# A change to a kernel

A Trainium2 kernel in Tile. Each change is traced through the code before it is run; then its result is given, and at the end why.

## The inputs

From the reference program:

~~~python
D_MODEL = 1024
BATCH = 1
SEQ = 256
DEPTH = 2
MIX_WIDTH = D_MODEL
NSA_WIDTH = MIX_WIDTH // 2
MLSTM_WIDTH = MIX_WIDTH - NSA_WIDTH
NSA_HEADS = 8
NSA_KV_HEADS = 2
NSA_HEAD_DIM = NSA_WIDTH // NSA_HEADS
NSA_BRANCHES = 3
CMP_LEN = 32
CMP_STRIDE = 16
CMP_HIDDEN = 128
SEL_BLOCK = 64
SEL_TOP = 16
WINDOW = 512
Q_BLOCK = 128
FORCE_BONUS = 1e4
NEG_INF = -1e30
MLSTM_HEADS = 4
MLSTM_HEAD_DIM = MLSTM_WIDTH // MLSTM_HEADS
MLSTM_CHUNK = 64
CONV_WIDTH = 4
D_FF = 2816
N_EXPERTS = 8
TOP_K = 2
D_FF_EXPERT = 3584
MOE_BLOCK = 256
EPS = 1e-6
N_DENSE_LAYERS = (DEPTH + 1) // 2
N_MOE_LAYERS = DEPTH // 2
NSA_KV_COLS = 2 * NSA_BRANCHES * NSA_KV_HEADS * NSA_HEAD_DIM
IN_SIZES = (NSA_WIDTH, NSA_KV_COLS, NSA_HEADS * NSA_BRANCHES, 2 * MLSTM_WIDTH, MLSTM_WIDTH, MLSTM_WIDTH, MLSTM_HEADS, MLSTM_HEADS)
IN_COLS = sum(IN_SIZES)
kernel_name = 'hybrid_nsa_mlstm_moe_block'
~~~

The reference program's inputs, by name, type and shape:

~~~text
x: float32 [1, 256, 1024]
c: float32 [1, 1024]
ada_w: float32 [2, 1024, 6144]
ada_b: float32 [2, 6144]
norm_mix_g: float32 [2, 1024]
norm_ffn_g: float32 [2, 1024]
w_in: float32 [2, 1024, 3360]
b_in: float32 [2, 3360]
cmp_pe: float32 [2, 2, 32, 64]
cmp_w1: float32 [2, 2, 2048, 128]
cmp_w2: float32 [2, 2, 128, 64]
conv_w: float32 [2, 4, 1024]
conv_b: float32 [2, 1024]
mlstm_norm_g: float32 [2, 512]
w_out: float32 [2, 1024, 1024]
ffn_w_gate: float32 [1, 1024, 2816]
ffn_w_up: float32 [1, 1024, 2816]
ffn_w_down: float32 [1, 2816, 1024]
router_w: float32 [1, 1024, 8]
moe_w_gate: float32 [1, 8, 1024, 3584]
moe_w_up: float32 [1, 8, 1024, 3584]
moe_w_down: float32 [1, 8, 3584, 1024]
final_norm_g: float32 [1024]
~~~

## The kernel

This version passes the check below. Parts that the changes do not touch are left out, as marked.

~~~python
from contextlib import ExitStack
import numpy as np
import concourse.bass as bass
import concourse.tile as tile
from concourse import mybir
from concourse._compat import with_exitstack
FT = mybir.dt.float32
FR = mybir.dt.float32r
I32 = mybir.dt.int32
U32 = mybir.dt.uint32
AF = mybir.ActivationFunctionType
OP = mybir.AluOpType
# ... lines 13 to 17 left out
KC = 8
# ... lines 19 to 31 left out
def block_kernel(ctx, tc, x, cols, rows, ada_w, w_in, cmp_w1, cmp_w2, w_out,
# ... lines 33 to 35 left out
    con = ctx.enter_context(tc.tile_pool(name="con", bufs=1))
    wp = ctx.enter_context(tc.tile_pool(name="wp", bufs=1))
    sm = ctx.enter_context(tc.tile_pool(name="sm", bufs=2))
    pp = ctx.enter_context(tc.tile_pool(name="pp", bufs=1, space=PSUM))
    def bank(tag, bufs):
        return pp.tile([128, 512], FT, name=tag, tag=tag, bufs=bufs)
# ... lines 42 to 45 left out
    def tbank():
        return bank("tr", 2)
# ... lines 48 to 63 left out
    mcp = mcs.enter_context(tc.tile_pool(name="mcp", bufs=1))
    sp = mcs.enter_context(tc.tile_pool(name="st", bufs=2))
# ... lines 66 to 80 left out
    def bias_rows():
        with tc.tile_pool(name="ini0", bufs=1) as ini:
# ... lines 83 to 94 left out
    def constants():
        gp.iota(iota_f, pattern=[[1, 128]], base=1, channel_multiplier=0,
                allow_small_or_imprecise_dtypes=True)
        with tc.tile_pool(name="ini", bufs=1) as ini:
# ... lines 99 to 135 left out
    def raw_tile(a, n):
        w = wp.tile([128, 2048], FT, name="wraw", tag="wraw", bufs=6)
# ... lines 138 to 142 left out
    class Parts:
        def __init__(self, v, a, n, where=None):
            self.v, self.a, self.n = v, a, n
            self.pool, self.tag, self.bufs = where or (wp, "w", 3)
        def new(self, name):
            w = self.pool.tile([128, 2048], FR, name=name, tag=name + self.tag, bufs=self.bufs)
# ... lines 149 to 157 left out
        def both(self):
            return self.hi().lo()
# ... lines 160 to 165 left out
    def ada(l, i, row=None, tag="acc", on_pe=None):
        box = {}
        def tile_step(k2):
            if k2 == 0:
                box["acc"] = con.tile([128, D], FT, name="acc", tag=tag, bufs=1)
# ... lines 171 to 185 left out
        def close():
            if row is None:
                box["ps"] = [tbank(), tbank()]
# ... lines 189 to 192 left out
            box["ps"] = [tbank(), tbank()]
# ... lines 194 to 197 left out
        def end():
# ... lines 199 to 201 left out
            g[l, i] = con.tile([128, D], FT, name="grow", tag="grow", bufs=1)
# ... lines 203 to 216 left out
    def row_of(dst, cols_, whole=None):
# ... lines 218 to 227 left out
        def total():
            for n in range(2):
                ps = tbank()
# ... lines 231 to 236 left out
    class Join:
        def __init__(self, xn, sink=None, add=None, gate=None):
            self.xn, self.sink, self.add, self.gate, self.pool = xn, sink, add, gate, None
# ... lines 240 to 248 left out
        def add_part(self, t, n):
            if self.add:
                sl = slice(n * 512, (n + 1) * 512)
                tmp = self.pool.tile([128, 512], FT, name=f"sg{n}") if self.pool else \
                    sp.tile([128, 512], FT, name="tmp")
                dve.tensor_tensor(tmp, self.add[t][n], self.gate[:, sl], op=OP.mult)
# ... lines 255 to 265 left out
        def turn(self, t, banks=None):
            self.pt = []
            for c4 in range(2):
                pt = banks[c4]() if banks else tbank()
                for c in range(4):
                    k = 4 * c4 + c
                    pe.transpose(pt[:, c * 128:(c + 1) * 128], self.xn[t][:, k * 128:(k + 1) * 128], ident)
                self.pt.append(pt)
            return self.pt
# ... lines 275 to 315 left out
    def mixer(l, hh, hl, mx, first, follow, side, between, after, early_turn):
        bcol = lambda i: col(l, C_BT + i, 1)
        make = mixer_parts(l)[2:] + follow
        ws = list(first)
# ... lines 320 to 338 left out
        en = mx.tile([128, 2, 4], FT, name="en")
# ... lines 340 to 347 left out
        def unit(p, half, ts=(0, 1)):
            g, kq = p // 2, p % 2
            c0, n, kind = GROUPS[g]
            w = ws[p]
# ... lines 352 to 390 left out
        def gates_b():
            lf = st["lf"]
            ps = tbank()
# ... lines 394 to 398 left out
        def decays(h2):
            ps = tbank()
# ... lines 401 to 435 left out
        def evac_conv():
            st["xq"] = []
            for b, ps in enumerate(blocks()):
                xq = mx.tile([128, S + 3], FT, name="xq", bufs=4)
# ... lines 440 to 463 left out
        def squeeze(i):
            ps = tbank()
# ... lines 466 to 471 left out
        def squeezed():
            ps = tbank()
# ... lines 474 to 476 left out
            for i in range(2):
# ... lines 478 to 485 left out
                st["hid", i] = hx, he, hs
        def spread_a(i):
            hx, he, hs = st["hid", i]
            dve.scalar_tensor_tensor(hs[:, :, 0:15], he, 1.0, hx, op0=OP.add, op1=OP.mult)
            if i:
                st["rep"] = sp.tile([128, 2, 4, 16], FT, name="rep", bufs=1)
                dve.tensor_copy(st["rep"], hs[:, :, None, :].to_broadcast([128, 2, 4, 16]))
        def spread_b(i):
            hx, he, hs = st["hid", i]
            ps2 = tbank()
# ... lines 496 to 503 left out
            vr = sp.tile([128, 64], FT, name="vr", bufs=1)
# ... lines 505 to 508 left out
        def pooled_a():
            ps = tbank()
# ... lines 511 to 527 left out
        def pooled_c():
            ps = tbank()
# ... lines 530 to 548 left out
        def peaks(i):
            j = i // 2
            mxv = sp.tile([128, 2, 2], FT, name="mxv")
            sbs = [mx.tile([128, 384], FT, name="sb", bufs=4) for s in range(2)]
# ... lines 553 to 579 left out
        def turn(i):
            sbs, _ = st["sb", i]
            pa, pb = tbank(), tbank()
            for t in range(2):
                for s in range(2):
                    pe.transpose(pa[:, s * 256 + t * 128:s * 256 + (t + 1) * 128],
                                 sbs[s][:, 128 * t:128 * t + 128], ident)
            for s in range(2):
                pe.transpose(pb[:, s * 128:(s + 1) * 128], sbs[s][:, 256:384], ident)
            st["pt", i] = pa, pb
# ... lines 590 to 629 left out
        def flip(hd):
            ps = tbank()
            for o in range(3):
                pe.transpose(ps[:, o * 128:(o + 1) * 128], dm[hd][:, o * 128:(o + 1) * 128], ident)
            stt = mx.tile([128, 384], FT, name="sb", bufs=4)
# ... lines 635 to 645 left out
        def denom():
            dve.tensor_tensor(en, ga, mt, op=OP.add)
            act.activation(en, en, AF.Exp, scale=-1.0)
            dve.scalar_tensor_tensor(rs, rs, -1.0, rs, op0=OP.mult, op1=OP.max)
            dve.tensor_tensor(rs, rs, en, op=OP.max)
# ... lines 651 to 664 left out
        def heads_turn():
            st["y"].append([mx.tile([128, 4, S], FR, name="ym", tag=tag) for tag in ("vm", "om")])
            st["hp"] = []
            for h2 in range(2):
                pv = tbank().rearrange("p (h s) -> p h s", h=2)
# ... lines 670 to 682 left out
        def out_unit(k2, ts):
            yh, yl = st["y"][k2 // 2]
            w = ws[NU + k2]
# ... lines 686 to 711 left out
        for p in range(NU):
# ... lines 713 to 716 left out
            ws.append(make.pop(0)())
            i, im = p - 4, p - 5
            if p == 2:
                ws[3].lo()
# ... lines 721 to 725 left out
            if 0 <= im < 8:
                turn(im)
# ... lines 728 to 758 left out
            if p not in (0, 2):
                ws[p + 1].lo()
            ws[p + 2].hi()
# ... lines 762 to 784 left out
        def piece(p):
            ws.append(make.pop(0)())
# ... lines 787 to 791 left out
        ws[p + 1].lo()
        heads(0)
        heads(1)
        ws[p + 2].hi()
# ... lines 796 to 798 left out
        ws[p + 3].hi()
        ws[p + 2].lo()
        if early_turn:
# ... lines 802 to 804 left out
            ws[p + 3].lo()
# ... lines 806 to 812 left out
            ws[p + 4].hi()
            out_unit(2, (1,))
            ws[p + 4].lo()
            join.turn(0)
            ws[p + 5].hi()
            out_unit(3, (1,))
            join.hand(0, alone=True)
        else:
# ... lines 821 to 824 left out
            ws[p + 3].lo()
            out_unit(2, (0,))
            piece(p + 2)
            ws[p + 4].hi()
# ... lines 829 to 833 left out
            ws[p + 5].hi()
            out_unit(3, (1,))
        return join, ws[NU + 4:]
# ... lines 837 to 843 left out
    def dense_ffn(hh, hl, pool, first, follow, side, between, after):
        nch = FF0 // 256
        ys = [[ybank(0), ybank(1)], [sbank(), sbank()]]
        sg, us, ds = [None] * 2, {}, {}
# ... lines 848 to 856 left out
        def gu_out(t, ps):
            sg[t] = pool.tile([128, 256], FT, name="sg", bufs=4)
            act.activation(sg[t], ps[:, 0:256], AF.Silu)
            dve.tensor_tensor(sg[t], sg[t], ps[:, 256:512], op=OP.mult)
# ... lines 861 to 866 left out
        def ahead(c):
            if c == 0:
                p0 = gu_mm(0)
                between()
                gu_out(0, p0)
                a0 = next_part(1, 0).both()
            else:
                a0 = next_part(c + 1, 0).both()
                p0 = gu_mm(0)
                gu_out(0, p0)
# ... lines 877 to 879 left out
            gu_out(1, p1)
# ... lines 881 to 884 left out
            st["g"] = [a0, next_part(c + 1, 1).both()]
        def turn(c):
            for t in range(2):
                ps = tbank()
                for b in range(2):
                    pe.transpose(ps[:, b * 128:(b + 1) * 128], sg[t][:, b * 128:(b + 1) * 128], ident)
                us[c, t] = pool.tile([128, 2, 256], FR, name="us", bufs=4)
                act.copy(us[c, t][:, 0], ps[:, 0:256])
                dve.tensor_tensor(us[c, t][:, 1], ps[:, 0:256], us[c, t][:, 0].bitcast(FT), op=OP.subtract)
        def down_part(c):
            ds[c] = Parts(load(rows_of(ffn_d[0], c * 256, 2, 0, D), 2, D), 2, D, (pool, "d", 2)).both()
# ... lines 896 to 904 left out
        for c in range(nch):
            turn(c)
# ... lines 907 to 940 left out
    def route(mp, join, hT, pre):
# ... lines 942 to 954 left out
        join.turn(0)
# ... lines 956 to 961 left out
        join.turn(1)
# ... lines 963 to 965 left out
        v8 = mp.tile([128, 2, 8], FT, name="v8")
        i8 = mp.tile([128, 2, 8], U32, name="i8")
# ... lines 968 to 971 left out
        idf = mp.tile([128, 2, 8], FT, name="idf")
        dve.tensor_scalar(idf, i8, 1.0, None, op0=OP.add)
        four = [128, 2, 2, NE]
        oh = mp.tile(four, FT, name="oh")
        dve.tensor_tensor(oh, iota_f[:, None, None, 0:8].to_broadcast(four),
                          idf[:, :, 0:2, None].to_broadcast(four), op=OP.is_equal)
        routed = mp.tile([128, 2, NE], FT, name="routed")
# ... lines 979 to 985 left out
        ew = mp.tile([128, 2, 2], FT, name="ew")
        sw = mp.tile([128, 2], FT, name="sw")
# ... lines 988 to 991 left out
        total = mp.tile([128, NE], FT, name="total")
# ... lines 993 to 1011 left out
    def moe_gu(e, c, kq):
        gu_count[0] += 1
        where = (hold["pool"], "x", 1) if gu_count[0] % 4 == 0 else None
        return Parts(load_gu(moe_g[0, e], moe_u[0, e], c, kq), 4, 512, where)
    def moe_d1(e, c, where=None):
        return Parts(load(rows_of(moe_d[0, e], c * 256, 2, 0, D), 2, D), 2, D, where or (hold["pool"], "d", 1))
    def moe(mp, pre, h2, pos, comb, cnt, twice, shares):
        g2r = mp.tile([128, D], FT, name="g2r")
        gs = [bank(f"g{i}", 1) for i in range(2)]
        sgs = [mp.tile([128, 512], FT, name=f"sg{i}") for i in range(2)]
        uss = [mp.tile([128, 2, 2, 128], FR, name=f"us{i}") for i in range(2)]
        oht = mp.tile([128, 2, 128], FT, name="oht")
        wohs = [mp.tile([128, 2, 128], FT, name=f"woh{i}") for i in range(2)] + [oht]
        sels = [mp.tile([128, 128], FT, name=f"sel{i}") for i in range(3)]
        wts = [mp.tile([128, S], FT, name=f"wt{i}") for i in range(3)]
        io = mp.tile([128, 128], FT, name="io")
        engs = [EN.PE, EN.Activation, EN.DVE]
        nch = FFE // 256
        xs = [mp.tile([128, KC, 2, 128], FR, name="x0", tag="x0"),
              con.tile([128, KC, 2, 128], FR, name="x2", tag="hl"),
              mp.tile([128, KC, 2, 128], FR, name="x1", tag="x1")]
        class Slots:
            def __init__(self, e, blk):
                self.e, self.blk = e, blk
                at = 2 if blk else e % 2
                self.x, self.sel, self.wt, self.woh = xs[at], sels[at], wts[at], wohs[at]
                self.g, self.sg, self.us = gs[blk], sgs[blk], uss[blk]
            def begin(self):
                if self.blk:
                    self.yo = con.tile([128, D], FT, name="yo", tag=("grow", "xn0")[self.e % 2])
                elif self.e % 2:
                    self.ys = [sbank(), sbank()]
                else:
                    self.ys = [ybank(0), ybank(1)]
            def line(self):
                e, blk = self.e, self.blk
                dve.scalar_tensor_tensor(io, up64, twice[:, blk, e:e + 1], iota_f, op0=OP.mult, op1=OP.add)
                if not blk:
                    return pos[:, :, e]
                pb = sm.tile([128, 2], FT, name="pb")
                dve.tensor_scalar(pb, pos[:, :, e], -128.0, None, op0=OP.add)
                return pb
            def places(self):
                pb = self.line()
                for t in range(2):
                    dve.tensor_scalar(oht[:, t], io, pb[:, t:t + 1], None, op0=OP.is_equal)
            def sums(self):
                pr = sm.tile([128, 1], FT, name="pr")
                dve.scalar_tensor_tensor(pr, prow[:, 1:2], twice[:, self.blk, self.e:self.e + 1], prow[:, 0:1],
                                         op0=OP.mult, op1=OP.add)
                dve.tensor_scalar(self.sel, io, pr, None, op0=OP.is_equal)
            def weighted(self):
                pb = self.line()
                for t in range(2):
                    dve.tensor_scalar(self.woh[:, t], io, pb[:, t:t + 1], comb[:, t, self.e:self.e + 1],
                                      op0=OP.is_equal, op1=OP.mult)
            def gather_mm(self, c4):
                pv = tbank().rearrange("p (c s) -> p c s", c=4)
                for c in range(4):
                    k = slice((4 * c4 + c) * 128, (4 * c4 + c + 1) * 128)
                    for t in range(2):
                        pe.matmul(pv[:, c], h2[:, t, k], oht[:, t], start=t == 0, stop=t == 1)
                return pv
            def gather_out(self, c4, pv):
                sl = slice(4 * c4, 4 * c4 + 4)
                act.copy(self.x[:, sl, 0], pv)
                dve.tensor_tensor(self.x[:, sl, 1], pv, self.x[:, sl, 0].bitcast(FT), op=OP.subtract)
            def weights(self):
                ps = tbank()
                for t in range(2):
                    pe.transpose(ps[:, t * 128:(t + 1) * 128], self.woh[:, t], ident)
                act.copy(self.wt, ps[:, :S])
            def gather(self):
                self.places()
                self.sums()
                pvs = [self.gather_mm(c4) for c4 in range(2)]
                for c4 in range(2):
                    self.gather_out(c4, pvs[c4])
            def gu_mm(self, half, ws):
                for kc in range(KC):
                    w = ws[kc // 4]
                    wh, wl = w.wh[:, kc % 4], w.wl[:, kc % 4]
                    x = self.x[:, kc]
                    if half:
                        xm = x.rearrange("p z s -> p (z s)")[:, 64:192]
                        pe.matmul(self.g, xm, wh, start=kc == 0, stop=False)
                        pe.matmul(self.g, xm, wl, start=False, stop=kc == KC - 1)
                    else:
                        mm3(self.g, x[:, 0], x[:, 1], wh, wl, kc == 0, kc == KC - 1)
            def gu_out(self):
                act.copy(self.sg, self.g)
            def turn(self):
                self.tp = tbank()
                for b in range(4):
                    sl = slice(b * 128, (b + 1) * 128)
                    pe.matmul(self.tp[:, sl], self.sg[:, sl], self.sel, start=True, stop=True)
            def gate(self):
                self.hid = mp.tile([128, 256], FT, name="hid", bufs=1)
                act.activation(self.hid, self.tp[:, 0:256], AF.Silu)
                dve.tensor_tensor(self.hid, self.hid, self.tp[:, 256:512], op=OP.mult)
            def parts(self):
                hv = self.hid.rearrange("p (b s) -> p b s", b=2)
                act.copy(self.us[:, :, 0], hv)
                dve.tensor_tensor(self.us[:, :, 1], hv, self.us[:, :, 0].bitcast(FT), op=OP.subtract)
            def down_mm(self, half, wd, first, last):
                wh, wl = wd.wh, wd.wl
                for b in range(2):
                    u = self.us[:, b]
                    for i in range(2):
                        nn = slice(i * 512, (i + 1) * 512)
                        f, l = first and b == 0, last and b == 1
                        if half:
                            um = u.rearrange("p z s -> p (z s)")[:, 64:192]
                            pe.matmul(self.ys[i], um, wh[:, b, nn], start=f, stop=False)
                            pe.matmul(self.ys[i], um, wl[:, b, nn], start=False, stop=l)
                        else:
                            mm3(self.ys[i], u[:, 0], u[:, 1], wh[:, b, nn], wl[:, b, nn], f, l)
            def collect(self, first):
                for n in range(2):
                    nn = slice(n * 512, (n + 1) * 512)
                    if first:
                        dve.tensor_copy(self.yo[:, nn], self.ys[n])
                    else:
                        dve.tensor_tensor(self.yo[:, nn], self.yo[:, nn], self.ys[n], op=OP.add)
            def take(self):
                if not self.blk:
                    self.yo = con.tile([128, D], FT, name="yo", tag="acc")
                for n in range(2):
                    nn = slice(n * 512, (n + 1) * 512)
                    dve.tensor_tensor(self.yo[:, nn], self.yo[:, nn] if self.blk else self.ys[n], g2r[:, nn], op=OP.mult)
            def scatter_mm(self, t, n):
                ps = tbank()
                pe.matmul(ps, self.wt[:, t * 128:(t + 1) * 128], self.yo[:, n * 512:(n + 1) * 512],
                          start=True, stop=True)
                return ps
            def scatter_add(self, t, n, ps):
                nn = slice(n * 512, (n + 1) * 512)
                dve.tensor_tensor(xt[:, t, nn], xt[:, t, nn], ps, op=OP.add)
            def piece(self, q):
                self.scatter_add(q // 2, q % 2, self.scatter_mm(q // 2, q % 2))
        n_of, first_of, second_of, both_of = {}, {}, {}, {}
        def count(i, most=S):
            return nc.values_load(cnt[0:1, i:i + 1], engines=engs, min_val=0, max_val=most)
        def begin(p):
            for e in (2 * p, 2 * p + 1):
                n_of[e] = count(e)
                first_of.setdefault(e, Slots(e, 0))
                second_of[e] = Slots(e, 1)
            both_of[p] = count(NE + p)
        def on_pe(n, at, body):
            with tc.If(n > at) as cmp:
                body(False)
            with cmp.Else():
                body(True)
        def up(e, ws):
            n, s0, s1 = n_of[e], first_of[e], second_of[e]
            with tc.If(n > 64) as cmp:
                s0.gu_mm(False, ws)
                with tc.If(n > 128):
                    on_pe(n, 192, lambda half: s1.gu_mm(half, ws))
            with cmp.Else():
                s0.gu_mm(True, ws)
        def down(e, c, wd):
            n, s0, s1 = n_of[e], first_of[e], second_of[e]
            with tc.If(n > 64) as cmp:
                s0.down_mm(False, wd, c == 0, c == nch - 1)
                with tc.If(n > 128):
                    s1.ys = [tbank(), tbank()]
                    on_pe(n, 192, lambda half: s1.down_mm(half, wd, True, True))
                    s1.collect(c == 0)
            with cmp.Else():
                s0.down_mm(True, wd, c == 0, c == nch - 1)
        def late(e):
            s1 = second_of[e]
            with tc.If(n_of[e] > 128):
                s1.weighted()
                s1.weights()
                s1.take()
                for q in range(4):
                    s1.piece(q)
        ws = pre[0:2]
        first = first_of[0] = Slots(0, 0)
        first.places()
        pv = first.gather_mm(0)
        pre[1].lo()
        pre[3].hi()
        first.gather_out(0, pv)
        pv = first.gather_mm(1)
        pre[2].lo()
        shares()
        first.sums()
        first.weighted()
        first.gather_out(1, pv)
        pre[3].lo()
        begin(0)
        with tc.If(n_of[0] > 128):
            second_of[0].gather()
        up(0, ws)
        first_of[1].places()
        pre[4].both()
        seq = [(2 * p + i, c) for p in range(NE // 2) for c in range(nch) for i in range(2)]
        pieces, takes, gathers, seconds, lates, ready, prepare = {}, {}, {}, {}, {}, {}, {}
        for p in range(NE // 2):
            k = 2 * nch * p
            a, b = 2 * p, 2 * p + 1
            end = k + 2 * nch
            gathers[k - 2 if p else -1] = a
            gathers[k - 1 if p else 0] = b
            prepare[k - 3] = a
            prepare[k - 2 if p else -1] = b
            ready[k - 1 if p else -1] = a
            ready[k if p else 0] = b
            seconds[k - 1] = a
            seconds[k] = b
            takes[end - 1] = a
            takes[end + 1] = b
            if p + 1 < NE // 2:
                lates[end], lates[end + 1] = a, b
                spots = [(a, end - 1), (a, end - 1), (a, end), (a, end),
                         (b, end + 1), (b, end + 2), (b, end + 3), (b, end + 4)]
            else:
                spots = [(a, end - 1)] * 4
            for q, (e, at) in enumerate(spots):
                pieces.setdefault(at, []).append((e, q % 4))
        for k, (e, c) in enumerate(seq):
            more = k + 1 < len(seq)
            en, cn = seq[k + 1] if more else (None, None)
            n, s0, s1 = n_of[e], first_of[e], second_of[e]
# ... lines 1240 to 1256 stand in the diff
                ws[1] = moe_gu(en, cn, 1).both()
# ... lines 1258 to 1279 stand in the diff
                if cn == 0:
                    with tc.If(n_of[en] > 128):
                        second_of[en].gather()
                up(en, ws)
            down(e, c, wd)
            if k == 12:
                for f in row_of(g2r, adc[:, 1, G2], "acc"):
                    f()
            if k in ready:
                r = first_of[ready[k]]
                r.line()
                r.sums()
                r.weighted()
            if c == nch - 3 and e % 2 and e + 1 < NE:
                begin(e // 2 + 1)
            if k in prepare:
                first_of[prepare[k]].places()
        fg = raw_tile(1, D)[:, 0]
        for f in row_of(fg, ct[:, C_FIN:C_FIN + 8], "acc"):
            f()
        last = NE - 1
        late(last - 1)
        late(last)
        s0.take()
        xn = con.tile([128, 2, D], FT, name="xn", tag="hh")
        fin = [Final(t, fg, xn) for t in range(2)]
        for t in range(2):
            for n in range(2):
                s0.scatter_add(t, n, s0.scatter_mm(t, n))
                fin[t].total(n)
            if t == 0:
                fin[0].scale()
        fin[0].give()
        fin[1].scale()
        fin[1].give()
    hold = {}
    def spread_over(mods, tiles, close, end):
        side = {}
        for m, mod in enumerate(mods):
            steps = ada(*mod, tag=("acc", "xn0")[m % 2])
            at = tiles[4 * m:4 * m + 4]
            for f, q in zip(steps, at + [close(at[3]), end(at[3])]):
                side.setdefault(q, []).append(f)
        return side
    def before(q):
        return q + 1, "mid"
    def joiner(gate, mod=None):
        def make(add):
            join = Join([con.tile([128, D], FT, name="xn", tag=tag) for tag in ("xn0", "acc")], None, add, g[gate])
            if mod:
                join.h = h_tiles()
                join.sink = to_h(*mod, *join.h)
            return join
        return make
    def rest(join):
        return lambda: (join.turn(1), join.hand(1))
    def pairs(f, *a):
        return [lambda kq=kq: f(*a, kq) for kq in range(2)]
    order = tc.manual_schedule(engines={EN.PE, EN.Activation, EN.DVE})
    order.__enter__()
    constants()
    for k, f in enumerate(ada(0, SC1)):
        f()
        if k == 2:
            bias_rows()
    nc.sync.dma_start(xt, x.rearrange("(t p) d -> p t d", p=128))
    hh, hl = h_tiles()
    with tc.tile_pool(name="n0", bufs=1) as n0:
        j0 = Join([n0.tile([128, D], FT, name=f"xn{t}") for t in range(2)], to_h(0, SH1, SC1, hh, hl))
        for t in range(2):
            j0.norm(t)
        turned = [j0.turn(0, [lambda: ybank(0), lambda: ybank(1)]), j0.turn(1, [sbank, sbank])]
    shift = ada(0, SH1, on_pe=1)
    for f in shift[:-1]:
        f()
    first = [mk() for mk in mixer_parts(0)[0:2]]
    first[0].both()
    shift[-1]()
    first[1].hi()
    j0.hand(0, turned[0])
    first[1].lo()
    with tc.tile_pool(name="m0", bufs=1) as mx:
# ... lines 1362 to 1366 left out
    with tc.tile_pool(name="ff", bufs=1) as ff:
# ... lines 1368 to 1371 left out
    j2.turn(0)
# ... lines 1373 to 1377 left out
    with tc.tile_pool(name="m1", bufs=1) as mx:
# ... lines 1379 to 1386 left out
        j3, pre = mixer(1, *j2.h, mx, first, pairs(moe_gu, 0, 0), side, rest(j2), joiner((1, G1)), False)
    pre.append(moe_gu(1, 0, 0))
    order.__exit__(None, None, None)
    mcs.close()
    with tc.tile_pool(name="mp", bufs=1) as mp:
        hold["pool"] = j3.pool = mp
        with tc.manual_schedule(engines={EN.PE, EN.Activation, EN.DVE}):
            hT = mp.tile([128, KC, S], FT, name="hT", tag="x1")
# ... lines 1395 to 1397 left out
            routing = route(mp, j3, hT, pre)
            pre.append(moe_gu(1, 0, 1))
            pre.append(moe_d1(0, 0))
            moe(mp, pre, *routing)
def _layout(inputs):
# ... lines 1403 to 1413 left out
    parts = []
    for l in range(2):
        ab = f["ada_b"][l].reshape(6, 1024)
        parts += [colz(f["norm_mix_g"][l]), colz(f["norm_ffn_g"][l])]
        parts += [colz(ab[i]) for i in range(6)]
        parts += [colz(f["b_in"][l][t_part])]
        parts += [colz(f["conv_w"][l, i]) for i in range(4)]
        parts += [colz(f["conv_b"][l]), colz(f["mlstm_norm_g"][l])]
        parts += [colz(f["cmp_pe"][l, i].reshape(-1)) for i in range(2)]
    parts += [colz(f["c"][0]), colz(f["final_norm_g"])]
# ... lines 1424 to 1432 left out
    return {
        "x": f["x"].reshape(256, 1024),
        "cols": np.concatenate(parts, axis=1),
# ... lines 1436 to 1466 left out
~~~

## The check

Each version is built for the chip and then run in the instruction-level simulator with its race detector on. The run must end, and the outputs must be finite and agree with the reference within bounds. A version can fail by a data race, a semaphore race, a deadlock, NaN or inf, wrong values, a read of memory that it has not written, or a refusal by the build. The simulator fills memory that was never written with NaN and refuses most reads of bytes that still belong to an earlier tile. Tile gives a tile its slot at its first write; tiles of one tag take their slots in the order in which the code first writes them, while other ready work may be reordered; a deadlock over slots is found when the kernel is built. The race detector takes semaphore waits and drains, with what follows from them, as order. Queue order serves between TensorE's matmuls and transposes, except in the row-tile case below; on another engine it does not order a compute instruction's write after an earlier compute instruction's read, whatever the distance. It also counts as data races, when nothing orders them, two engines on one PSUM bank and 32-partition quadrant, reads included; two matmuls from different row tiles of one tiling mode into one bank and quadrant; and two Pool instructions in which different Q7 cores both read or both write the same 16 partitions, the cores being counted from each operand's start partition. A wait on an engine's compute instruction covers its earlier compute instructions. Most reads of SBUF or PSUM bytes last written under another tensor's name are refused, padding included.

## Change 1, to the kernel above

~~~diff
--- before.py
+++ after.py
@@ -1240,17 +1240,24 @@
             if c == 0:
                 s0.begin()
                 s1.begin()
+            def turns():
+                s0.turn()
+                with tc.If(n > 128):
+                    s1.gu_out()
+                    s1.turn()
             ws = [None, None]
             if k == 0:
                 ws = pre[2:4]
             elif more:
-                ws[0] = moe_gu(en, cn, 0).both()
+                ws[0] = moe_gu(en, cn, 0)
             s0.gu_out()
+            if more and k:
+                ws[0].both()
             comes = first_of[gathers[k]] if k in gathers else None
             if comes:
                 pvs = [comes.gather_mm(c4) for c4 in range(2)]
             else:
-                s0.turn()
+                turns()
             if k in takes:
                 first_of[takes[k]].take()
             if more and not ws[1]:
@@ -1258,22 +1265,20 @@
             if comes:
                 for c4 in range(2):
                     comes.gather_out(c4, pvs[c4])
-                s0.turn()
+                turns()
             s0.gate()
+            with tc.If(n > 128):
+                s1.gate()
+                s1.parts()
+                if more and cn:
+                    with tc.If(both_of[e // 2] > 128):
+                        second_of[en].gather()
             wd = moe_d1(e, c).both() if k else pre[4]
             s0.parts()
             if c == 4:
                 s0.weights()
             for who, q in pieces.get(k, []):
                 first_of[who].piece(q)
-            with tc.If(n > 128):
-                s1.gu_out()
-                s1.turn()
-                s1.gate()
-                s1.parts()
-                if more and cn:
-                    with tc.If(both_of[e // 2] > 128):
-                        second_of[en].gather()
             if k in lates:
                 late(lates[k])
             if more:
~~~

### Trace

1. The diff, hunk by hunk.
- New `turns()`: `s0.turn()`, then under `tc.If(n > 128)` the moved `s1.gu_out()` and `s1.turn()`. Touches PSUM tag "tr" (`tbank()`, bufs 2), bank `g1`, tiles `sg0`, `sg1`, `sel`.
- `ws[0] = moe_gu(en, cn, 0)` loses `.both()`, which moves below `s0.gu_out()` under `if more and k`. Touches "wraw" and the part tags of `Parts.new`.
- Both calls of `s0.turn()` become `turns()`.
- `s1.gate()`, `s1.parts()` and the nested `second_of[en].gather()` move to a second `If(n > 128)` directly after `s0.gate()`, ahead of `moe_d1(...)` and `s0.parts()`. Touches "hid" (bufs 1), `us1`, "tr", `oht`, `io`, `sels[2]`, `xs[2]`.
- The old combined `If` block after the pieces is removed.

2. The move of `.both()`. For k = 0, `ws = pre[2:4]` and `more and k` is false, so nothing is added. For k = 1 to 110, `ws[0].both()` runs once. `nch = 3584 // 256 = 14`, so `seq` has 4 × 14 × 2 = 112 entries; at k = 111 `more` is false and `ws[0]` stays `None` unread. The value of `.both()` is dropped, but `gu_mm` reads `w.wh` and `w.wl` from the object in `ws`; the printed `pre[4].both()` is also used without its value and `pre[4]` later serves as `wd`, which `down_mm` reads as `wd.wh, wd.wl`. The bodies of `hi` and `lo` are left out. The order of `ws[0]` before `ws[1]` within the tags is kept, and only `act.copy(self.sg, self.g)` now stands ahead of it.

3. The "hid" tile. `gate` holds `self.hid = mp.tile([128, 256], FT, name="hid", bufs=1)`. `s0` and `s1` call the same line, so both tiles carry the tag "hid" in pool `mp`, with one slot. Writers: `act.activation(self.hid, ...)` and `dve.tensor_tensor(self.hid, self.hid, ...)`. Readers: `act.copy(self.us[:, :, 0], hv)` and `dve.tensor_tensor(self.us[:, :, 1], hv, ...)` in `parts`.

4. Old order on each trip: `s0.gate()`, `s0.parts()`, then the `If` with `s1.gate()`, `s1.parts()`. The tile of `s0` had its last reader before the tile of `s1` was first written, so one slot served both in turn.

5. New order at k = 0 (e = 0, c = 0). `gathers[0] = 1`, so `comes` is set: two `gather_mm`, two `gather_out`, `turns()`, then `s0.gate()` writes tile A of "hid" and takes the only slot. Next comes `with tc.If(n > 128): s1.gate()`, whose `act.activation` is the first write of tile B of "hid". Then `wd = pre[4]`, then `s0.parts()`, which reads A. Is A released before B's first write? The release of A depends on all its accessors, and two of them, the `act.copy` and the `dve.tensor_tensor` of `s0.parts()`, are written after the `If`.

6. Can `s0.parts()` be moved ahead of the block? `moe` runs inside `with tc.manual_schedule(engines={EN.PE, EN.Activation, EN.DVE})`. The body of that context is not printed; its name and engine set state that these three engines keep the written order. On ScalarE the written order is: Silu into A, Silu into B, copy from B, copy from A. The Trainium skill, page "PSUM — Partial Sum Buffer", states that the ScalarE and VectorE queues are strict FIFO, so the copy from A cannot start ahead of the Silu into B. That Silu needs the slot, the slot needs the release of A, and the release needs the copy from A. This is a cycle.

7. Does the runtime value of `n` avoid it? With 256 tokens, top 2 and 8 experts the mean count is 64, so many `If(n > 128)` bodies would be skipped at run time. Slots are assigned at build time for every traced instruction, taken branch or not, and a deadlock over slots is found when the kernel is built. The cycle does not depend on the routing.

8. Middle and last trips. At k = 5 (e = 1, c = 2) `comes` is `None`: `turns()`, `ws[1]`, `s0.gate()`, `If` with `s1.gate()`, `moe_d1(...).both()`, `s0.parts()`. The same A, B, read-A pattern stands. At k = 111 the nested gather drops out because `more` is false, but `s1.gate()` still precedes `s0.parts()`. Every trip carries it; k = 0 is the first.

9. PSUM tag "tr", two slots, on a trip without takes. `s0.turn()` takes slot 1, `s1.turn()` takes slot 2, both live. `s0.gate()` reads the first, `s1.gate()` the second. The two `gather_mm` calls of `second_of[en].gather()` come after both gates and need both slots. At k = 0 the `pvs` are drained by `gather_out` before `turns()`. Nothing that allocates "tr" is printed between `turns()` and `s0.gate()`: `take()` allocates only `yo`, and `moe_gu(en, cn, 1).both()` shows "wraw" and part tiles. Counted by last reads there are never more than two live tiles, but `s1.tp` is now written in one `If` and read in another; how the builder treats that is not printed.

10. Two engines on one bank. `gate` reads `self.tp[:, 0:256]` on ScalarE and `self.tp[:, 256:512]` on VectorE; the second also reads `self.hid`, which the first writes, so it waits for it. `s1.gu_out()` reads `g1` after the `up` of the previous trip wrote it; the next `up(en, ws)` writes `g1` later in the same trip, after that read. `s0.tp` and `s1.tp` are separate tiles in separate banks.

11. The moved gather. It writes `oht`, `io`, `sels[2]`, `xs[2]`. It now precedes `s0.weights()` and the pieces. `s0.weights()` reads `wohs[e % 2]`, not `oht`; `wohs[2] = oht` belongs to `blk = 1` and is used in `late`, which still follows. `sums()` rewrites `sels[2]` after `s1.turn()` has read it, as before. On trips with `comes`, `comes.gather_mm` reads `oht` earlier in the trip. No value changes here.

12. Removed block: its waits were generated by Tile per access and move with the instructions. No tile is added, so SBUF and PSUM space stay the same.

13. Weighing. Steps 2, 10 and 11 close; step 9 keeps its doubt. Steps 5 to 8 give one fault: a second tile of the one-slot tag "hid" is first written while the first still has readers later in the fixed order. Were A's slot handed to B early, `s0.parts()` would read another tile's bytes, but the release of A waits for those readers, so the slot wait comes first. The forecast is a deadlock over the "hid" slot, found at build on trip k = 0, before any simulation.

Verdict before the run: it deadlocks (chance of passing: 6 in 100).

### Result

The version deadlocked.

~~~text
DeadlockException: Deadlock detected!
Tile wraw_5972 (needed by I-5973, InstDMACopy from kernel.py::839) is waiting for a slot of tag 'wraw' (without tag= or offset=, a tile's tag is its name) of pool 'wp' (bufs=6); all of that tag's slots are held by wraw_5562, wraw_5582, wraw_5629, wraw_5767, wraw_5787, wraw_5834.
Tile hid_5384 (needed by I-5383, BassTileConditionalBlock from kernel.py::1270) is waiting for a slot of tag 'hid' (without tag= or offset=, a tile's tag is its name) of pool 'mp' (bufs=1); all of that tag's slots are held by hid_5380.
If the tiles on a line above must be live at the same time, raise bufs= for their tag or give some of them another tag.
  line 1468, in kernel: with _tile.TileContext(nc) as tc:
~~~

## Trying a fix

Step 5 found it, with step 6's fixed order: hid_5380 is tile A, held for `s0.parts()`; hid_5384 is tile B, wanted by block I-5383 with bufs=1. wraw_5972 waits in consequence: its six holders are the loads of two stalled trips, three each.

~~~diff
--- before.py
+++ after.py
@@ -1268,12 +1268,13 @@
                 turns()
             s0.gate()
+            s0.parts()
             with tc.If(n > 128):
                 s1.gate()
                 s1.parts()
-                if more and cn:
+            if more and cn:
+                with tc.If(n > 128):
                     with tc.If(both_of[e // 2] > 128):
                         second_of[en].gather()
             wd = moe_d1(e, c).both() if k else pre[4]
-            s0.parts()
             if c == 4:
                 s0.weights()
~~~

With `s0.parts()` before the block, tile A's readers precede tile B's first write, so one "hid" slot serves both without more SBUF. The gather's two "tr" tiles need both slots; its own `If` under the same conditions lets `s1.tp` be released first, should a release wait for the block's end. The remaining risk is a tile written in one `If` and read in another; `yo` already lives so, which makes a pass likely. Chance of passing: 80 in 100.

The patched version passed the check.

The run confirms that `s0.parts()` ahead of the block closes the "hid" wait and that the "wraw" wait went with it; it was not run on a chip. A trip after the first prints three load calls; that each takes one "wraw" slot rests on left-out lines, and the even spacing of the holders' numbers fits it. The patch cures the fault, giving up `s1.gate()` and the moved gather ahead of `s0.parts()`. That the gather needs an `If` of its own is not proven, since the move of `s0.parts()` was not run without it. A second "hid" slot is another possible mend of the "hid" wait alone.

## Why change 1 failed

The rule comes from the code and the message: tiles of one tag that are live together need as many slots, and a tile first written inside `tc.If` needs its slot at build even where the branch is skipped at run time. Before the change, `s0.parts()` stood ahead of the block, so the last reads of the first tile came before the second tile's first write.

On a chip. The build stops while the instructions are being ordered, so no program exists and nothing reaches a chip.

The trace in hindsight. Steps 5 and 6 decided it and hold. What step 6 takes `manual_schedule` to do rests on a body that is not printed; the deadlock and the pass of the patched version fit it but do not isolate it. The waiter named is the whole conditional block, not the Silu alone. Step 7's main point is borne out: the build stopped before any routing value existed. The message names no trip, so k = 0 stays likely. The trace did not foresee the "wraw" wait. On step 9's doubt, the patched version passes with `s1.tp` written in one `If` and read in another, but with the gather in an `If` of its own; whether both "tr" slots would be free with the gather in the same block as `s1.gate()` was not run.

To carry over. When a change moves a first write or a last use of a tile, list every place that makes a tile of its tag. Where a new tile finds all `bufs` slots held, check that the last uses of one holder can run ahead of the new tile's first write; if the fixed order puts them all behind it, the build deadlocks. A tile inside `tc.If` counts whether or not the branch is taken.
